# A change to a kernel

A Trainium2 kernel in Tile. Each change is traced through the code before it is run; then its result is given, and at the end why.

## The inputs

From the reference program:

~~~python
D_MODEL = 1024
BATCH = 1
SEQ = 2048
DEPTH = 2
N_A_LAYERS = DEPTH // 2
N_B_LAYERS = DEPTH - N_A_LAYERS
HEAD_DIM = 128
GDN_HEADS = D_MODEL // HEAD_DIM
GDN_DK = HEAD_DIM
GDN_DV = HEAD_DIM
GDN_WIDTH = GDN_HEADS * HEAD_DIM
CONV_K = 4
CHUNK = 64
FOX_HEADS = D_MODEL // HEAD_DIM
FOX_WIDTH = FOX_HEADS * HEAD_DIM
Q_BLOCK = 128
EPS = 1e-6
kernel_name = "yoco_gdn_fox_hybrid"
_drawn_inputs = setup_inputs
def setup_inputs(seed: int = 0) -> dict:
    key = jax.random.key(seed)
    ks = jax.random.split(key, 24)
    D, W, H = D_MODEL, GDN_WIDTH, GDN_HEADS
    nA, nB = N_A_LAYERS, N_B_LAYERS
    def nrm(k, shape, fan_in):
        return jax.random.normal(k, shape, jnp.float32) * (fan_in ** -0.5)
    def gain(k, shape):
        return 1.0 + 0.05 * jax.random.normal(k, shape, jnp.float32)
    dt = jnp.exp(jax.random.uniform(ks[5], (nA, H), jnp.float32, math.log(1e-3), math.log(1e-1)))
    return {
        "x": jax.random.normal(ks[0], (BATCH, SEQ, D), jnp.float32),
        "gdn_pre_norm": gain(ks[1], (nA, D)),
        "gdn_w_in": nrm(ks[2], (nA, D, 4 * W + 2 * H), D),
        "gdn_conv_w": nrm(ks[3], (nA, CONV_K, 3 * W), CONV_K),
        "gdn_a_log": jnp.log(jax.random.uniform(ks[4], (nA, H), jnp.float32, 1.0, 16.0)),
        "gdn_dt_bias": dt + jnp.log(-jnp.expm1(-dt)),
        "gdn_o_norm": gain(ks[6], (nA, GDN_DV)),
        "gdn_w_out": nrm(ks[7], (nA, W, D), W),
        "gdn_post_norm": gain(ks[8], (nA, D)),
        "kv_norm": gain(ks[9], (D,)),
        "kv_w": nrm(ks[10], (D, 2 * FOX_WIDTH + FOX_HEADS), D),
        "kv_forget_bias": 1.0 + 0.5 * jax.random.normal(ks[11], (FOX_HEADS,), jnp.float32),
        "kv_k_norm": gain(ks[12], (HEAD_DIM,)),
        "fox_pre_norm": gain(ks[13], (nB, D)),
        "fox_w_in": nrm(ks[14], (nB, D, 2 * FOX_WIDTH), D),
        "fox_q_norm": gain(ks[15], (nB, HEAD_DIM)),
        "fox_w_out": nrm(ks[16], (nB, FOX_WIDTH, D), FOX_WIDTH),
        "fox_post_norm": gain(ks[17], (nB, D)),
    }
def setup_inputs(seed=0):
    import zlib
    import numpy as np
    out = dict(_drawn_inputs(seed))
    spreads = {}
    factors = {'kv_k_norm': 3.379, 'fox_q_norm': 3.12}
    for name, (base, spread) in spreads.items():
        noise = np.random.default_rng([zlib.crc32(name.encode()), seed]).standard_normal(out[name].shape)
        drawn = base * np.exp(spread * noise) if base else spread * noise
        out[name] = __import__('jax').numpy.asarray(drawn.astype(out[name].dtype))
    for name, factor in factors.items():
        out[name] = (out[name] * factor).astype(out[name].dtype)
    return out
~~~

## The kernel

This version passes the check below. Parts that the changes do not touch are left out, as marked.

~~~python
import math
from contextlib import ExitStack
import concourse.bass as bass
import concourse.tile as tile
from concourse import mybir
from concourse.masks import make_identity
from concourse._compat import with_exitstack
F32 = mybir.dt.float32
F32R = mybir.dt.float32r
BF16 = mybir.dt.bfloat16
I32 = mybir.dt.int32
AF = mybir.ActivationFunctionType
ALU = mybir.AluOpType
PSUM = bass.MemoryType.PSUM
DRAM = bass.MemoryType.DRAM
P = 128
L = 2048
D = 1024
H = 8
KT = D // P
EPS = 1e-6
# ... lines 22 to 26 left out
C_KVN = 105
C_FPN = 113
C_KN = 121
C_QN = 122
def f(ap):
    return ap.bitcast(F32)
class K:
    pass
def setup(k, ins):
    nc, cp = k.nc, k.cp
    k.ident = cp.tile([P, P], F32, name="ident")
# ... lines 38 to 44 left out
    sb0 = sp.enter_context(k.tc.tile_pool(name="sb0", bufs=1, side="left"))
# ... lines 46 to 52 left out
    rows = sb0.tile([P, P], F32, name="rows")
# ... lines 54 to 61 left out
    k.cols = cp.tile([P, P], F32, name="cols")
    with k.tc.tile_pool(name="ps0", bufs=1, space=PSUM) as pp:
        pt = pp.tile([P, P], F32, name="pt0")
# ... lines 65 to 69 left out
    k.qns = cp.tile([P, 1], F32, name="qns")
    nc.vector.tensor_scalar(out=k.qns, in0=k.cols[:, C_QN:C_QN + 1], scalar1=SCALE, scalar2=None, op0=ALU.mult)
def softplus(k, pool, t, shape, nm):
    nc = k.nc
    def tl(s):
        return pool.tile(shape, F32, tag="sp_" + s, name=f"sp_{s}_{nm}")
    a = tl("a")
    nc.vector.scalar_tensor_tensor(out=a, in0=t, scalar=-1.0, in1=t, op0=ALU.mult, op1=ALU.max)
    e = tl("e")
    nc.scalar.activation(e, a, AF.Exp, scale=-1.0)
    u = tl("u")
    nc.vector.tensor_scalar(out=u, in0=e, scalar1=1.0, scalar2=None, op0=ALU.add)
    lnu = tl("l")
    nc.scalar.activation(lnu, u, AF.Ln)
    d = tl("d")
    nc.vector.tensor_scalar(out=d, in0=u, scalar1=1.0, scalar2=None, op0=ALU.subtract)
    z = tl("z")
    nc.vector.tensor_scalar(out=z, in0=d, scalar1=0.0, scalar2=None, op0=ALU.is_equal)
    nc.vector.tensor_tensor(out=d, in0=d, in1=z, op=ALU.add)
    r = tl("r")
    nc.vector.reciprocal(r, d)
    nc.vector.tensor_tensor(out=r, in0=r, in1=lnu, op=ALU.mult)
    nc.vector.tensor_tensor(out=r, in0=r, in1=z, op=ALU.add)
    nc.vector.tensor_tensor(out=r, in0=r, in1=e, op=ALU.mult)
    sp = tl("o")
    nc.vector.scalar_tensor_tensor(out=sp, in0=t, scalar=0.0, in1=r, op0=ALU.max, op1=ALU.add)
    return sp
def rsqrt(k, out, x, n):
    k.nc.gpsimd.tensor_tensor(out=out, in0=x, in1=k.mhalf[:, :n], op=ALU.pow)
def split(k, hi, lo, src, eng=None):
    i = k.nc.scalar.copy(hi, src)
    (eng or k.nc.vector).tensor_tensor(out=lo, in0=src, in1=f(hi), op=ALU.subtract)
    return i.ins
def mm3(nc, out, ah, al, bh, bl, start, stop):
# ... lines 104 to 110 stand in the diff
    U = G * CH
    def pool(st, name, bufs, side, **kw):
        return st.enter_context(tc.tile_pool(name=name, bufs=bufs, side=side, **kw))
    c1 = pool(chain, "gc1", 1, "left")
    c2 = pool(chain, "gc2", 2, "left")
    ps = pool(chain, "gcs", 2, "left", space=PSUM)
    pd = pool(chain, "gcd", 2, "left", space=DRAM)
    p1 = pool(proj_, "gp1", 1, "right")
    p2 = pool(proj_, "gp2", 2, "right")
    pm = pool(proj_, "gpm", 2, "right", space=PSUM)
    pq = pool(proj_, "gpq", 2, "right", space=PSUM)
    w_in = ins["gdn_w_in"][0]
    x = ins["x"][0]
    wab = p1.tile([P, KT, P], F32R, name="wab")
    wab_f = p1.tile([P, KT, 16], F32, name="wab_f")
    wz = p1.tile([P, P], F32, name="wab_z")
    nc.gpsimd.memset(wz, 0.0)
    nc.gpsimd.tensor_copy(wab, wz.unsqueeze(1).to_broadcast([P, KT, P]))
    nc.sync.dma_start(wab_f, w_in[:, 4 * D:4 * D + 16].rearrange("(t p) c -> p t c", p=P))
    nc.scalar.copy(wab[:, :, 0:16], wab_f)
    nc.vector.tensor_tensor(out=wab[:, :, 16:32], in0=wab_f, in1=f(wab[:, :, 0:16]), op=ALU.subtract)
    dtb = p1.tile([P, H], F32, name="dtb")
    nc.sync.dma_start(dtb, ins["gdn_dt_bias"].to_broadcast([P, H]))
    alog = p1.tile([P, H], F32, name="alog")
    nc.sync.dma_start(alog, ins["gdn_a_log"].to_broadcast([P, H]))
    negA = p1.tile([P, H], F32, name="negA")
    nc.scalar.activation(negA, alog, AF.Exp)
    nc.vector.tensor_scalar(out=negA, in0=negA, scalar1=-1.0, scalar2=None, op0=ALU.mult)
    halo = p1.tile([P, 24, 3], F32, name="halo")
    nc.gpsimd.memset(halo, 0.0)
    S = c1.tile([P, H, P], F32, name="S")
    nc.gpsimd.memset(S, 0.0)
    Tn = c1.tile([P, U, 64], F32, name="Tn")
    nc.gpsimd.memset(Tn, 0.0)
    NB = 4 * U
    NG = P // NB
    NS = 32 // NG
    unit = c1.tile([P, NS, 32], F32, name="unit")
    nc.gpsimd.memset(unit, 0.0)
    for cg in range(NG):
        un = unit[cg * NB:(cg + 1) * NB]
        nc.gpsimd.affine_select(out=un, in_=un, pattern=[[-NG, NS], [1, 32]], compare_op=ALU.not_equal,
# ... lines 153 to 158 stand in the diff
        nc.sync.dma_start(w_d[ct, 0], f(wh))
        nc.sync.dma_start(w_d[ct, 1], f(wl))
    def bc(ap, n):
        return ap.unsqueeze(1).to_broadcast([ap.shape[0], n, ap.shape[-1]])
    def prep(qt):
        t0 = qt * TB
        q_ = f"q{qt}"
        xts = []
        xss = p2.tile([P, 4], F32, tag="xss", name=f"xss_{q_}")
        for tt in range(4):
            xt = p2.tile([P, D], F32, tag="x", bufs=4, name=f"x_{q_}_{tt}")
            with tc.high_priority() if qt == 0 else ExitStack():
                nc.sync.dma_start(xt, x[t0 + tt * P:t0 + (tt + 1) * P, :])
            junk = p1.tile([P, D], BF16, tag="junk", name=f"jx_{q_}_{tt}")
            nc.scalar.activation(junk, xt, AF.Square, accum_out=xss[:, tt:tt + 1])
            xts.append(xt)
        if qt == 0:
            for ct, pool_, tag, shape in ((H, c1, "Ai", [P, 32, 32]), (0, c2, "attn", [P, U, P])):
                wr = pool_.tile(shape, F32, tag=tag, name=f"wr0_{ct}").rearrange("p a b -> p (a b)")
                first[ct] = wr = wr.rearrange("p (t c) -> p t c", c=P)
                nc.sync.dma_start(wr, w_in[:, ct * P:(ct + 1) * P].rearrange("(t p) c -> p t c", p=P))
        xrs = p2.tile([P, 4], F32, tag="xrs", name=f"xrs_{q_}")
        step = 1 if qt == 0 else 4
        for tt in range(0, 4, step):
            some = slice(tt, tt + step)
            nc.vector.tensor_scalar(out=xss[:, some], in0=xss[:, some], scalar1=1.0 / D, scalar2=EPS, op0=ALU.mult,
                                    op1=ALU.add)
            rsqrt(k, xrs[:, some], xss[:, some], step)
        for tt in range(4):
# ... lines 188 to 190 left out
        def turn(kt):
            pt = pm.tile([P, TB], F32, tag="tr", name=f"ptx_{q_}_{kt}")
            for tt in range(4):
                nc.tensor.transpose(out=pt[:, tt * P:(tt + 1) * P], in_=xts[tt][:, kt * P:(kt + 1) * P],
                                    identity=k.ident)
            g = k.cols[:, C_PRE + kt:C_PRE + kt + 1]
            nc.scalar.activation(xh[kt], pt, AF.Copy, scale=g)
            nc.vector.scalar_tensor_tensor(out=xl[kt], in0=pt, scalar=g, in1=f(xh[kt]),
                                           op0=ALU.mult, op1=ALU.subtract)
        def decay():
# ... lines 201 to 222 left out
            gh = p2.tile([P, CH, H], F32R, tag="gh", name=f"gh_{q_}")
            nc.vector.tensor_copy(gh, g)
            gl = p2.tile([P, CH, H], F32R, tag="gl", name=f"gl_{q_}")
            nc.vector.tensor_tensor(out=gl, in0=g, in1=f(gh), op=ALU.subtract)
            pg = pq.tile([P, 2, CH * H], F32, tag="kkq", name=f"pg_{q_}")
# ... lines 228 to 238 left out
            return beta, gh, gl, eg, neg
        if qt > 0:
            for kt in range(KT):
                turn(kt)
            return [xh, xl, *decay()]
        state = [xh, xl]
        turns.extend((lambda kt=kt: turn(kt)) for kt in range(KT))
        turns.append(lambda: state.extend(decay()))
        return state
    def project(qt, hg, state, tiles):
        xh, xl = state[:2]
        q_ = f"q{qt}"
        gn = f"{q_}g{hg}"
        kqs, vRs, kds, late = [], [], [], []
        At = c2.tile([P, U, P], F32, tag="At", name=f"At_{gn}")
        attn = c2.tile([P, U, P], F32, tag="attn", name=f"attn_{gn}")
        zT = c2.tile([P, G, TB], F32, tag="zT", name=f"zT_{gn}")
        rq = c2.tile([P, U], F32, tag="rq", name=f"rq_{gn}")
        brk2 = c2.tile([P, U], F32, tag="brk2", name=f"brk2_{gn}")
        def wsplit(col, nm):
            ct = col // P
            wh = p2.tile([P, KT, P], F32R, tag="wh", bufs=4, name=f"wh_{nm}")
            wl = p2.tile([P, KT, P], F32R, tag="wl", bufs=4, name=f"wl_{nm}")
# ... lines 262 to 267 stand in the diff
            else:
                wr = p2.tile([P, D], F32, tag="x", bufs=4, name=f"wr_{nm}").rearrange("p (t c) -> p t c", c=P)
                nc.sync.dma_start(wr, w_in[:, col:col + P].rearrange("(t p) c -> p t c", p=P))
            nc.scalar.copy(wh, wr)
            for i in range(0, KT, 2):
                nc.gpsimd.tensor_tensor(out=wl[:, i:i + 2], in0=wr[:, i:i + 2], in1=f(wh[:, i:i + 2]), op=ALU.subtract)
            kept.append((ct, wh, wl))
            if len(kept) > 2:
                keep()
            return wh, wl
        def proj(col, nm):
            wh, wl = wsplit(col, nm)
            pp = pm.tile([P, TB], F32, tag="mm", name=f"pp_{nm}")
            if turns:
                turns.pop(0)()
            for kt in range(KT):
                if len(turns) > 1:
                    turns.pop(0)()
                mm3(nc, pp, wh[:, kt, :], wl[:, kt, :], xh[kt], xl[kt], kt == 0, kt == KT - 1)
                if kt == 6 and len(pend) > 1:
                    pend.pop(0)()
                yield
            if turns:
                turns.pop(0)()
            return pp
        def decays(h, E):
            rg = p1.tile([P, 2, CH, P], F32R, tag="rg", name=f"rg_{q_}_{h}")
# ... lines 295 to 304 left out
        for hl in range(G):
            h = hg * G + hl
            us = slice(hl * CH, (hl + 1) * CH)
            kq = c2.tile([P, CH, 2, P], F32, tag="kq", bufs=4, name=f"kq_{q_}_{h}")
# ... lines 309 to 339 left out
                    th = p2.tile([P, TB], F32, tag="th", bufs=3, name=f"th_{nm}")
# ... lines 341 to 349 left out
                        pt = pm.tile([P, CH, P], F32, tag="tr", name=f"pt_{nm}")
# ... lines 351 to 354 left out
                                junk = p2.tile([P, P], BF16, tag="junk2", name=f"j_{nm}_{c}")
# ... lines 356 to 388 left out
        for hl in range(G):
# ... lines 390 to 393 left out
            th = p2.tile([P, TB], F32, tag="th", bufs=3, name=f"thz_{q_}_{h}")
# ... lines 395 to 428 left out
        px = ps.tile([P, U, 32], F32, tag="sc", name=f"px_{gn}")
# ... lines 430 to 438 left out
        py = ps.tile([P, U, 32], F32, tag="sc", name=f"py_{gn}")
# ... lines 440 to 480 left out
                R = c2.tile([P, P], F32, tag="R", bufs=3, name=f"R_{un}")
# ... lines 482 to 513 left out
            s1 = c1.tile([P, U], F32, tag="s1", name=f"s1_{gn}")
# ... lines 515 to 517 left out
            s2 = c1.tile([P, U], F32, tag="s2", name=f"s2_{gn}")
            rsqrt(k, s2, s1, U)
            nc.vector.tensor_tensor(out=s2, in0=s2, in1=rq, op=ALU.mult)
        for hl in range(G):
# ... lines 522 to 535 left out
    pend = []
    state = prep(0)
    sides = []
# ... lines 539 to 554 left out
H_LAG = 3
def weave(main, sides, to_end=False):
# ... lines 557 to 569 left out
class Wout:
    def __init__(self, k, nm, oT_d, st, side, raw=None):
        self.k, self.nm, self.oT = k, nm, oT_d
        self.p2 = st.enter_context(k.tc.tile_pool(name=nm + "2", bufs=2, side=side))
        self.raw = raw or (lambda name: self.p2.tile([P, D], F32, tag="wr", bufs=3, name=name))
        self.two = []
    def open2(self, st, side):
        tc, nm = self.k.tc, self.nm
        self.p1 = st.enter_context(tc.tile_pool(name=nm + "1", bufs=1, side=side))
        self.py = st.enter_context(tc.tile_pool(name=nm + "y", bufs=2, side=side))
        self.pm = st.enter_context(tc.tile_pool(name=nm + "m", bufs=4, side=side, space=PSUM))
    def weights(self, w, post, ahead=()):
        k, nm, p1 = self.k, self.nm, self.p1
        nc = k.nc
        self.wh, self.wl = [t[0] for t in ahead], [t[1] for t in ahead]
        for kt in range(len(ahead), KT):
# ... lines 586 to 597 left out
        k, p2, nc = self.k, self.p2, self.k.nc
# ... lines 599 to 605 left out
    def run(self, res, out, rstd=None):
        k, nm, py, wh, wl, pb = self.k, self.nm, self.py, self.wh, self.wl, self.pb
        nc = k.nc
        def sums(tt):
            return [self.pm.tile([P, 512], F32, tag="mm", name=f"pp{nm}_{tt}_{hf}") for hf in range(2)]
# ... lines 611 to 613 left out
        def finish(tt, pps):
            n = f"{nm}_{tt}"
            rows = slice(tt * P, (tt + 1) * P)
            xr = py.tile([P, D], F32, tag="xr", name="xr" + n)
            nc.sync.dma_start(xr, res[rows, :])
            ss = py.tile([P, 2], F32, tag="ss", name="ss" + n)
            y = py.tile([P, D], F32, tag="y", name="y" + n)
            for hf in range(2):
                cs = slice(hf * 512, hf * 512 + 512)
                nc.scalar.activation(y[:, cs], pps[hf], AF.Square, accum_out=ss[:, hf:hf + 1])
            s1 = py.tile([P, 1], F32, tag="s1", name="s1" + n)
            nc.vector.tensor_tensor(out=s1, in0=ss[:, 0:1], in1=ss[:, 1:2], op=ALU.add)
            nc.vector.tensor_scalar(out=s1, in0=s1, scalar1=1.0 / D, scalar2=EPS, op0=ALU.mult, op1=ALU.add)
            rs = py.tile([P, 1], F32, tag="rs", name="rs" + n)
            rsqrt(k, rs, s1, 1)
            for hf in range(2):
                cs = slice(hf * 512, hf * 512 + 512)
                nc.vector.scalar_tensor_tensor(out=y[:, cs], in0=pps[hf], scalar=rs, in1=pb[:, cs],
                                               op0=ALU.mult, op1=ALU.mult)
                add = nc.gpsimd if tt < L // P - 1 or rstd is not None else nc.vector
                add.tensor_tensor(out=y[:, cs], in0=y[:, cs], in1=xr[:, cs], op=ALU.add)
                nc.sync.dma_start(out[rows, cs], y[:, cs])
            if rstd is not None:
                for hf in range(2):
                    nc.scalar.activation(xr[:, hf * 512:hf * 512 + 512], y[:, hf * 512:hf * 512 + 512], AF.Square,
                                         accum_out=ss[:, hf:hf + 1])
                nc.vector.tensor_tensor(out=s1, in0=ss[:, 0:1], in1=ss[:, 1:2], op=ALU.add)
                nc.vector.tensor_scalar(out=s1, in0=s1, scalar1=1.0 / D, scalar2=EPS, op0=ALU.mult, op1=ALU.add)
                rsqrt(k, rstd[:, tt:tt + 1], s1, 1)
        early = 5
        two = [(self.two[tt], sums(tt)) for tt in range(2)]
        for kt in range(early):
            for t in two:
                for hf in range(2):
                    product(t, kt, hf)
                    yield
        for tt in range(L // P):
            t = two[tt] if tt < 2 else (self.load(tt), sums(tt))
            for hf in range(2):
                for kt in range(early if tt < 2 else 0, KT):
                    product(t, kt, hf)
                    yield
            if tt > 0:
# ... lines 657 to 820 stand in the diff
        self.k = k
        self.pa = st.enter_context(k.tc.tile_pool(name="aa", bufs=2, side="right"))
    def run(self, dram, oT_d, stl, str_, w_out, then):
        k, pa = self.k, self.pa
        kT_d, qT_d, v_d, z_d, c_d = dram
        nc, tc = k.nc, k.tc
        NT = L // P
        p1 = stl.enter_context(tc.tile_pool(name="a1", bufs=1, side="left"))
        p2 = stl.enter_context(tc.tile_pool(name="a2", bufs=2, side="left"))
        pv = str_.enter_context(tc.tile_pool(name="a3", bufs=2, side="right"))
        pp_o = str_.enter_context(tc.tile_pool(name="ao", bufs=2, side="right", space=PSUM))
        pp_t = str_.enter_context(tc.tile_pool(name="at", bufs=3, side="right", space=PSUM))
        pp_s = str_.enter_context(tc.tile_pool(name="as", bufs=3, side="right", space=PSUM))
        self.ahead = []
        self.raw = lambda name: p2.tile([P, 2, D], F32, tag="cd", name=name)[:, 0]
        def ahead():
            def half(pool, tag, w, bufs=None):
                nn[0] += 1
                kw = {"bufs": bufs} if bufs else {}
                return pool.tile([P, w], F32R, tag=tag, name=f"wa{nn[0]}", **kw)[:, 0:512]
            nn = [0]
            for kt in range(KT):
                if kt % 2 == 0:
                    wr = p2.tile([P, 2, D], F32, tag="cd", name=f"wra{kt}")
                    nc.sync.dma_start(wr, w_out[kt * P:(kt + 2) * P, :].rearrange("(t p) c -> p t c", p=P))
# ... lines 846 to 976 left out
                    nm = p2.tile([P, 1], F32, tag="nm", name="nm" + n2)
# ... lines 978 to 989 left out
            pt = pp_t.tile([P, 512], F32, tag="pt", name=f"pt{n}")
# ... lines 991 to 993 left out
            ph = pv.tile([P, 512], F32R, tag="ph", bufs=A_AHEAD + 2, name=f"ph{n}")
# ... lines 995 to 1028 left out
        for i, (h, g, j) in enumerate(steps):
# ... lines 1030 to 1043 left out
            if i > len(steps) - A_LEAD and (i - len(steps) + A_LEAD) % 2 == 1:
                next(out_w, None)
# ... lines 1046 to 1050 left out
            ph, pl, cs = ws[i]
            vh, vl = vals[h, j // 4]
            vs = slice(j % 4 * P, j % 4 * P + P)
            mm3(nc, po[:, cs], vh[:, vs], vl[:, vs], ph[:, cs], pl[:, cs], j == 0, j == 4 * g + 3)
            if j == 4 * g + 3:
                ot = pv.tile([P, 512], F32, tag="ot", name=f"ot{h}_{g}")
                nc.vector.tensor_tensor(out=ot, in0=po, in1=gT, op=ALU.mult)
                nc.sync.dma_start(oT_d[h, :, g * 512:g * 512 + 512], ot)
A_LEAD = 22
A_KV = {"k": 5, "v": 6}
A_AHEAD = 3
@with_exitstack
def tile_yoco(ctx, tc, *args):
    ins = dict(zip(_INS, args[:-1]))
    out = args[-1]
    k = K()
    k.nc, k.tc = tc.nc, tc
    k.cp = ctx.enter_context(tc.tile_pool(name="const", bufs=1, side="left"))
    dp = ctx.enter_context(tc.tile_pool(name="dram", bufs=1, space=DRAM))
# ... lines 1070 to 1075 stand in the diff
    chain, proj_, wo, sa, ar, sb, al, ar2, wf, wf2 = (ExitStack() for _ in range(10))
    w1 = []
# ... lines 1078 to 1111 stand in the diff
            w2.append(Wout(k, "wf", o2, wf, "left", at.raw))
        w2[0].two.append(w2[0].load(len(w2[0].two)))
    at.run(dram, o2, al, ar2, ins["fox_w_out"][0], load_w2)
    w2 = w2[0]
    ar2.close()
    w2.open2(wf2, "right")
    w2.weights(ins["fox_w_out"][0], ins["fox_post_norm"], at.ahead)
    for _ in w2.run(h_d, out[0]):
        pass
    wf2.close()
    ar.close()
    wf.close()
    al.close()
_INS = ["x", "gdn_pre_norm", "gdn_w_in", "gdn_conv_w", "gdn_a_log", "gdn_dt_bias", "gdn_o_norm", "gdn_w_out",
        "gdn_post_norm", "kv_norm", "kv_w", "kv_forget_bias", "kv_k_norm", "fox_pre_norm", "fox_w_in", "fox_q_norm",
        "fox_w_out", "fox_post_norm"]
_OUTS = [((1, L, D), "float32")]
def kernel(**inputs):
# ... lines 1130 to 1136 left out
    for name in _INS:
        a = _np.ascontiguousarray(inputs[name])
        arrays[f"in_{name}_dram"] = a
        args.append(nc.dram_tensor(f"in_{name}_dram", a.shape, _mybir.dt.from_np(a.dtype), kind="ExternalInput").ap())
    for i, (shape, dtype) in enumerate(_OUTS):
        dt = _mybir.dt.from_np(_np.dtype(dtype))
        args.append(nc.dram_tensor(f"out_{i}_dram", shape, dt, kind="ExternalOutput").ap())
# ... lines 1144 to 1147 left out
~~~

## The check

Each version is built for the chip and then run in the instruction-level simulator with its race detector on. The run must end, and the outputs must be finite and agree with the reference within bounds. A version can fail by a data race, a semaphore race, a deadlock, NaN or inf, wrong values, a read of memory that it has not written, or a refusal by the build. The simulator fills memory that was never written with NaN and refuses most reads of bytes that still belong to an earlier tile. Tile gives a tile its slot at its first write; tiles of one tag take their slots in the order in which the code first writes them, while other ready work may be reordered; a deadlock over slots is found when the kernel is built.

## Change 1, to the kernel above

~~~diff
--- before.py
+++ after.py
@@ -104,7 +104,7 @@
     nc.tensor.matmul(out, ah, bh, start=start, stop=False)
     nc.tensor.matmul(out, ah, bl, start=False, stop=False)
     nc.tensor.matmul(out, al, bh, start=False, stop=stop)
-def gdn(k, ins, oT_d, chain, proj_, after_proj):
+def gdn(k, ins, oT_d, chain, proj_, after_proj, wg_d):
     nc, tc = k.nc, k.tc
     NQ, TB, CH = 4, 512, 4
     G = 2
@@ -153,6 +153,19 @@
                                 fill=1.0, base=-cg, channel_multiplier=0)
     w_d = pool(chain, "gwd", 1, "left", space=DRAM).tile([32, 2, P, KT, P], F32, name="w_d")
     kept = []
+    gained = [(i, kt) for i in range(4) for kt in range(KT)]
+    count = [0]
+    def gain():
+        count[0] += 1
+        if count[0] % 3 or not gained:
+            return
+        i, kt = gained.pop(0)
+        wn, base, col = (("kv_w", 0, C_KVN), ("fox_w_in", 0, C_FPN), ("kv_w", D, C_KVN), ("fox_w_in", D, C_FPN))[i]
+        w = ins[wn] if wn == "kv_w" else ins[wn][0]
+        wr = p2.tile([P, D], F32, tag="x", bufs=4, name=f"wgr{i}_{kt}")
+        nc.sync.dma_start(wr, w[kt * P:(kt + 1) * P, base:base + D])
+        nc.scalar.activation(wr, wr, AF.Copy, scale=k.cols[:, col + kt:col + kt + 1])
+        nc.sync.dma_start(wg_d[i, kt], wr)
     turns, first = [], {}
     def keep():
         ct, wh, wl = kept.pop(0)
@@ -262,6 +275,7 @@
             if qt > 0:
                 nc.sync.dma_start(f(wh), w_d[ct, 0])
                 nc.sync.dma_start(f(wl), w_d[ct, 1])
+                gain()
                 return wh, wl
             if ct in first:
                 wr = first.pop(ct)
@@ -657,164 +671,300 @@
                 finish(*last)
             last = (tt, t[1])
         finish(*last)
-FORGET = 11
+PRODUCTS = ("P1", "P6", "P7", "P5", "P2", "P4", "P3")
 class Shared:
-    def __init__(self, k, ins, dram, st):
+    KINDS = ("k", "q", "v", "z")
+    BLOCKS = (((0, 0), (1, 1)), ((2, 2), (3, 0), (4, 1)), ((5, 2), (6, 0), (7, 1)))
+    def __init__(self, k, ins, dram, wg_d, st):
         tc = k.tc
-        self.k, self.ins = k, ins
+        self.k, self.ins, self.wg = k, ins, wg_d
         self.kT, self.qT, self.v, self.z, self.c = dram
+        self.a1 = st.enter_context(tc.tile_pool(name="sA", bufs=1, side="left"))
         self.p1 = st.enter_context(tc.tile_pool(name="s1", bufs=1, side="left"))
         self.p2 = st.enter_context(tc.tile_pool(name="s2", bufs=2, side="left"))
         self.ph = st.enter_context(tc.tile_pool(name="sh", bufs=2, side="left", space=PSUM))
-        self.hT = {}
+        self.rows = {}
+        self.quads = {}
     def open2(self, st):
         tc = self.k.tc
-        self.q1 = st.enter_context(tc.tile_pool(name="t1", bufs=1, side="right"))
-        self.q2 = st.enter_context(tc.tile_pool(name="t2", bufs=2, side="right"))
-        self.pm = st.enter_context(tc.tile_pool(name="tm", bufs=2, side="right", space=PSUM))
-        self.pr = st.enter_context(tc.tile_pool(name="tr", bufs=2, side="right", space=PSUM))
-    def hprep(self, tb, h_d):
+        def pool(name, bufs, **kw):
+            return st.enter_context(tc.tile_pool(name=name, bufs=bufs, side="right", **kw))
+        self.rw = pool("tw", 3)
+        self.tt = pool("tt", 1)
+        self.rg = pool("tg", 3)
+        self.a2 = pool("tA", 1)
+        self.q1 = pool("t1", 1)
+        self.q2 = pool("t2", 2)
+        self.py = pool("ty", 3, space=PSUM)
+        self.px = pool("tx", 3, space=PSUM)
+    def prep(self, p, slot, h_d):
         k, p1, p2 = self.k, self.p1, self.p2
         nc = k.nc
-        hh = p2.tile([P, KT, 512], F32R, tag="hh", name=f"hh{tb}")
-        hl = p2.tile([P, KT, 512], F32R, tag="hl", name=f"hl{tb}")
-        for i in range(4):
-            tt = tb * 4 + i
-            ht = p2.tile([P, D], F32, tag="ht", name=f"ht{tt}")
+        q = {}
+        for i in range(2):
+            tt = 2 * p + i
+            ht = p2.tile([P, D], F32, tag="ht", bufs=1, name=f"ht{tt}")
             nc.sync.dma_start(ht, h_d[tt * P:(tt + 1) * P, :])
             nc.vector.tensor_scalar(out=ht, in0=ht, scalar1=k.hrs[:, tt:tt + 1], scalar2=None, op0=ALU.mult)
             for kg in range(2):
-                pt = self.ph.tile([P, 4, P], F32, tag="ht", name=f"pth{tt}_{kg}")
+                pt = self.ph.tile([P, 4, P], F32, tag="tr", name=f"pth{tt}_{kg}")
                 for j in range(4):
                     kt = kg * 4 + j
                     nc.tensor.transpose(out=pt[:, j, :], in_=ht[:, kt * P:(kt + 1) * P], identity=k.ident)
-                dh = hh[:, kg * 4:kg * 4 + 4, i * P:(i + 1) * P]
-                nc.scalar.copy(dh, pt)
-                nc.vector.tensor_tensor(out=hl[:, kg * 4:kg * 4 + 4, i * P:(i + 1) * P], in0=pt, in1=f(dh),
-                                        op=ALU.subtract)
+                q[i, kg] = p2.tile([P, 4, P], F32, tag=f"q{i}{kg}", name=f"q{p}_{i}{kg}")
+                nc.scalar.copy(q[i, kg], pt)
                 yield
-        self.hT[tb] = (hh, hl)
-    KINDS = (("k", "kv_w", 0, C_KVN), ("q", "fox_w_in", 0, C_FPN), ("v", "kv_w", D, C_KVN), ("z", "fox_w_in", D, C_FPN))
-    def wsplit(self, i, half):
+        pool = self.a2 if slot == 2 else self.a1
+        def parts(src, name):
+            hi = pool.tile([P, 4, P], F32R, tag=f"h{name}_{slot}", name=f"h{name}_{p}")
+            lo = pool.tile([P, 4, P], F32R, tag=f"l{name}_{slot}", name=f"l{name}_{p}")
+            split(k, hi, lo, src)
+            self.rows[name, slot] = hi, lo
+        def both(out, a, b, op):
+            nc.gpsimd.tensor_tensor(out=out, in0=a, in1=b, op=op)
+        s1 = p2.tile([P, 4, P], F32, tag="s1", name=f"s1_{p}")
+        both(s1, q[1, 0], q[1, 1], ALU.add)
+        parts(q[0, 0], "P1")
+        yield
+        both(q[1, 0], q[0, 0], q[1, 0], ALU.subtract)
+        both(q[0, 0], s1, q[0, 0], ALU.subtract)
+        parts(q[0, 0], "P6")
+        yield
+        parts(q[1, 0], "P7")
+        yield
+        parts(s1, "P5")
+        yield
+        parts(q[0, 1], "P2")
+        yield
+        parts(q[1, 1], "P4")
+        yield
+        both(q[0, 1], q[0, 1], q[0, 0], ALU.subtract)
+        parts(q[0, 1], "P3")
+        yield
+    def forget_weights(self):
         k = self.k
         nc = k.nc
-        kind, wn, base, gcol = self.KINDS[i // 4]
-        w = self.ins[wn] if wn == "kv_w" else self.ins[wn][0]
-        col = base + (i % 4) * 256
-        nm = f"{kind}{i % 4}_{half}"
-        pool = (self.p1, self.q1)[i % 2] if i else self.p1
-        n = 256 + (H if i == FORGET else 0)
-        wh = pool.tile([P, KT, 256 + H], F32R, tag="wh", name=f"wh_{nm}")[:, :, 0:n]
-        wl = pool.tile([P, KT, 256 + H], F32R, tag="wl", name=f"wl_{nm}")[:, :, 0:n]
+        self.wf = self.q1.tile([P, 12, P], F32R, name="wf")
+        wz = self.q2.tile([P, 2, 512], F32, tag="cc", bufs=4, name="wfz")
+        nc.gpsimd.memset(wz[:, 0, 0:P], 0.0)
+        nc.gpsimd.tensor_copy(self.wf, wz[:, 0, 0:P].unsqueeze(1).to_broadcast([P, 12, P]))
+        wr = wz[:, 1, 0:12 * H].rearrange("p (t h) -> p t h", h=H)
+        nc.sync.dma_start(wr[:, 0:KT], self.ins["kv_w"][:, 2 * D:2 * D + H].rearrange("(t p) c -> p t c", p=P))
+        for kt in range(KT):
+            nc.vector.tensor_scalar(out=wr[:, kt], in0=wr[:, kt], scalar1=k.cols[:, C_KVN + kt:C_KVN + kt + 1],
+                                    scalar2=None, op0=ALU.mult)
+        nc.vector.tensor_tensor(out=wr[:, KT:12], in0=wr[:, 4:KT], in1=wr[:, 0:4], op=ALU.subtract)
+        nc.scalar.copy(self.wf[:, :, 0:H], wr)
+        nc.vector.tensor_tensor(out=self.wf[:, :, H:2 * H], in0=wr, in1=f(self.wf[:, :, 0:H]), op=ALU.subtract)
+        self.t = self.q1.tile([P, L // P, H], F32, name="ft")
+    def forget(self, p, slot):
+        k, q1 = self.k, self.q1
+        nc = k.nc
+        pf = self.ph.tile([P, 4, P], F32, tag="tr", name=f"pf{p}")
+        for i, terms in enumerate(((("P1", 0), ("P2", 4)), (("P5", 0), ("P4", 8)))):
+            for j, (name, w0) in enumerate(terms):
+                for kt in range(4):
+                    for n, part in enumerate(self.rows[name, slot]):
+                        nc.tensor.matmul(pf[:, i], self.wf[:, w0 + kt], part[:, kt], start=i + j + kt + n == 0,
+                                         stop=j + kt + n == 5, skip_group_check=True)
+        fT = q1.tile([32, 2, P], F32, tag="fT", name=f"fT{p}")
+        nc.vector.tensor_copy(fT, pf[0:32, 0:2])
+        yield
+        pf2 = self.ph.tile([P, 4, P], F32, tag="tr", name=f"pg{p}")
+        for i in range(2):
+            nc.tensor.transpose(out=pf2[:, i, 0:32], in_=fT[:, i], identity=k.ident[0:32, 0:32])
+        f2 = q1.tile([P, 2, 2 * H], F32, tag="f2", name=f"f2{p}")
+        nc.vector.tensor_copy(f2, pf2[:, 0:2, 0:2 * H])
+        nc.vector.tensor_tensor(out=self.t[:, 2 * p:2 * p + 2], in0=f2[:, :, 0:H], in1=f2[:, :, H:2 * H], op=ALU.add)
+    def raw(self, g):
+        kind, j = g % 8 // 2, g % 2
         for hf in range(2):
-            wr = self.p1.tile([P, KT // 2, 256 + H], F32, tag="wr", name=f"wr_{nm}_{hf}")[:, :, 0:n]
-            nc.sync.dma_start(wr, w[hf * 512:hf * 512 + 512, col:col + n].rearrange("(t p) c -> p t c", p=P))
-            for j in range(KT // 2):
-                kt = hf * KT // 2 + j
-                g = k.cols[:, gcol + kt:gcol + kt + 1]
-                nc.scalar.activation(wh[:, kt], wr[:, j], AF.Copy, scale=g)
-                nc.vector.scalar_tensor_tensor(out=wl[:, kt], in0=wr[:, j], scalar=g, in1=f(wh[:, kt]),
-                                               op0=ALU.mult, op1=ALU.subtract)
-        return wh, wl
-    def run(self, half, first):
+            w = self.rw.tile([P, 4, 2, 256], F32, tag="w", name=f"w{g}_{hf}")
+            self.k.nc.sync.dma_start(w.rearrange("p t a b -> p t (a b)"),
+                                     self.wg[kind, hf * 4:hf * 4 + 4, :, j * 512:j * 512 + 512].rearrange("t p c -> p t c"))
+            self.quads[g, hf] = w
+    def sums(self, g, i):
+        lo, hi = self.quads[g, 0], self.quads[g, 1]
+        T = self.quads
+        a, b = {1: (lo[:, :, 1], lo[:, :, 0]), 2: (hi[:, :, 1], T.get((g, "T1"))), 3: (hi[:, :, 1], lo[:, :, 1]),
+                4: (hi[:, :, 0], T.get((g, "T2")))}[i]
+        t = T[g, f"T{i}"] = T[g, "T2"] if i == 4 else self.tt.tile([P, 4, 256], F32, tag=f"T{i}", name=f"T{g}_{i}")
+        self.k.nc.gpsimd.tensor_tensor(out=t, in0=a, in1=b, op=ALU.subtract)
+    def columns(self, g, name):
+        src = {"P1": lambda: self.quads[g, 0][:, :, 0], "P2": lambda: self.quads[g, 1][:, :, 0],
+               "P3": lambda: self.quads[g, 1][:, :, 1], "P4": lambda: self.quads[g, "T4"],
+               "P5": lambda: self.quads[g, "T1"], "P6": lambda: self.quads[g, "T2"],
+               "P7": lambda: self.quads[g, "T3"]}[name]()
+        hi = self.rg.tile([P, 4, 256], F32R, tag="gh", name=f"gh{g}_{name}")
+        lo = self.rg.tile([P, 4, 256], F32R, tag="gl", name=f"gl{g}_{name}")
+        split(self.k, hi, lo, src)
+        return hi, lo
+    def run(self, h_d):
         k, q2 = self.k, self.q2
         nc = k.nc
-        last = None
-        if half == 0:
-            self.t = self.q1.tile([P, L // P, H], F32, name="ft")
-        for i in range(16):
-            kind, cp_ = self.KINDS[i // 4][0], i % 4
-            wh, wl = first if i == 0 else self.wsplit(i, half)
-            pts = [None]
-            def project(tp, kind=kind, cp_=cp_, wh=wh, wl=wl, i=i):
-                n = f"{kind}{cp_}_{tp}"
-                hh, hl = self.hT[tp // 2]
-                if i == FORGET:
-                    pp = [self.pr.tile([P, 256 + H], F32, tag=f"tr{j}", name=f"pp{n}_{j}") for j in range(2)]
+        NG = 8 * len(self.BLOCKS)
+        work = [(g, name) for g in range(NG) for name in PRODUCTS]
+        ready = []
+        ahead = 2
+        pend = []
+        def tick():
+            for e in list(pend):
+                e[0] -= 1
+                if e[0] < 0:
+                    pend.remove(e)
+                    e[1]()
+        self.raw(0)
+        for i in (1, 2, 3):
+            self.sums(0, i)
+        for n in range(ahead):
+            ready.append(self.columns(*work[n]))
+        self.forget_weights()
+        later = []
+        for n, (g, name) in enumerate(work):
+            b, gi = g // 8, g % 8
+            pairs = self.BLOCKS[b]
+            pi = n % 7
+            if pi == 0:
+                cc, X, Y = {}, {}, {}
+                if g + 1 < NG:
+                    self.raw(g + 1)
+                self.sums(g, 4)
+            if g + 1 < NG and pi in (2, 4, 5):
+                self.sums(g + 1, {2: 1, 4: 2, 5: 3}[pi])
+            if n + ahead < len(work):
+                ready.append(self.columns(*work[n + ahead]))
+            bh, bl = ready.pop(0)
+            for p, slot in pairs:
+                ah, al = self.rows[name, slot]
+                nm = f"{g}_{p}"
+                if name == "P1":
+                    X[p] = self.px.tile([P, 2, 256], F32, tag="X", name=f"X{nm}")
+                    cc[p] = q2.tile([P, 2, 512], F32, tag="cc", bufs=4, name=f"cc{nm}")
+                elif name == "P7":
+                    Y[p] = self.py.tile([P, 2, 256], F32, tag="Y", name=f"Y{nm}")
+                R = X[p][:, int(name == "P6")] if name in ("P1", "P6", "P2") else Y[p][:, int(name in ("P5", "P3"))]
+                first = name in ("P1", "P7")
+                last = name in ("P2", "P6", "P4", "P3")
+                for kt in range(4):
+                    for j, (a, w) in enumerate(((ah, bh), (ah, bl), (al, bh))):
+                        nc.tensor.matmul(R, a[:, kt], w[:, kt], start=first and kt + j == 0,
+                                         stop=last and kt + j == 5, skip_group_check=True)
+                c = cc[p]
+                c11, c12, c21, c22 = (c[:, i, j * 256:j * 256 + 256] for i in range(2) for j in range(2))
+                if name in ("P1", "P2"):
+                    nc.scalar.copy(c11, R)
                 else:
-                    pp = self.pm.tile([P, 2, 2, P], F32, tag="mm", name="pp" + n)
-                for j in range(2):
-                    ts_ = slice((tp % 2 * 2 + j) * P, (tp % 2 * 2 + j + 1) * P)
-                    dst = pp[j] if i == FORGET else pp[:, j].rearrange("p a b -> p (a b)")
-                    for kt in range(KT):
-                        mm3(nc, dst, hh[:, kt, ts_], hl[:, kt, ts_], wh[:, kt], wl[:, kt], kt == 0, kt == KT - 1)
-                return pp
-            def finish(tp, pp, kind=kind, cp_=cp_, pts=pts, i=i):
-                n = f"{kind}{cp_}_{tp}"
-                if kind in "kq":
-                    ss = q2.tile([P, 4], F32, tag="kss", name="kss" + n)
-                    for i in range(4):
-                        junk = q2.tile([P, P], BF16, tag="junk2", name=f"j{n}_{i}")
-                        nc.scalar.activation(junk, pp[:, i // 2, i % 2], AF.Square, accum_out=ss[:, i:i + 1])
-                    nc.vector.tensor_scalar(out=ss, in0=ss, scalar1=1.0 / P, scalar2=EPS, op0=ALU.mult, op1=ALU.add)
-                    rs = q2.tile([P, 4], F32, tag="krs", name="krs" + n)
-                    rsqrt(k, rs, ss, 4)
-                    kn = q2.tile([P, 4, P], F32, tag="vt", name="kn" + n)
-                    for i in range(4):
-                        nc.vector.tensor_scalar(out=kn[:, i], in0=pp[:, i // 2, i % 2], scalar1=rs[:, i:i + 1],
-                                                scalar2=None, op0=ALU.mult)
-                    if tp % 2 == 0:
-                        pts[0] = [self.pr.tile([P, 512], F32, tag=f"tr{i}", name=f"ptr{n}_{i}") for i in range(2)]
-                    for i in range(4):
-                        o = (tp % 2 * 2 + i // 2) * P
-                        nc.tensor.transpose(out=pts[0][i % 2][:, o:o + P], in_=kn[:, i], identity=k.ident)
-                    if tp % 2 == 1:
-                        for i in range(2):
-                            kt_ = q2.tile([P, 512], F32, tag="kt", name=f"kt{n}_{i}")
-                            gain = k.cols[:, C_KN:C_KN + 1] if kind == "k" else k.qns
-                            nc.scalar.activation(kt_, pts[0][i], AF.Copy, scale=gain)
-                            dst = self.kT if kind == "k" else self.qT
-                            nc.sync.dma_start(dst[cp_ * 2 + i, :, (tp - 1) * 256:(tp + 1) * 256], kt_)
+                    dst, src = {"P6": (c12, c11), "P7": (c21, c12), "P5": (c22, c21), "P4": (c21, c21), "P3": (c12, c12)}[name]
+                    nc.vector.tensor_tensor(out=dst, in0=src, in1=R, op=ALU.add)
+                if name == "P3":
+                    self.finish(g, p, c, pend)
+                tick()
+            if b + 1 < len(self.BLOCKS):
+                nxt = self.BLOCKS[b + 1]
+                if b == 0:
+                    if gi == 1 and pi == 0:
+                        later = [self.prep(*nxt[0], h_d)]
+                    if gi == 1:
+                        next(later[0], None)
+                    if gi == 2:
+                        next(later[0], None)
+                    soon = nxt[1:]
                 else:
-                    vt = q2.tile([P, 2, 2 * P], F32, tag="vt", name="vt" + n)
-                    if i != FORGET:
-                        ppf = pp.rearrange("p j a b -> p j (a b)")
-                    if i == FORGET:
-                        for j in range(2):
-                            nc.scalar.copy(vt[:, j], pp[j][:, 0:256])
-                            nc.vector.tensor_copy(self.t[:, tp * 2 + j], pp[j][:, 256:256 + H])
-                    elif kind == "v":
-                        nc.scalar.copy(vt, ppf)
-                    else:
-                        th = q2.tile([P, 2, 2 * P], F32, tag="th", name="th" + n)
-                        nc.scalar.activation(th, ppf, AF.Tanh, scale=0.5)
-                        nc.vector.scalar_tensor_tensor(out=vt, in0=th, scalar=1.0, in1=ppf, op0=ALU.add, op1=ALU.mult)
-                    dst = self.v if kind == "v" else self.z
-                    nc.sync.dma_start(dst[tp * 256:tp * 256 + 256, cp_ * 256:cp_ * 256 + 256]
-                                      .rearrange("(j p) c -> p j c", p=P), vt)
-            for tp in range(half * 4, half * 4 + 4):
-                pp = project(tp)
-                if last is not None:
-                    last[0](*last[1:])
-                    if i == FORGET + 1 and tp == L // P // 2 - 4:
-                        self.gates()
-                last = (finish, tp, pp)
-        last[0](*last[1:])
+                    soon = nxt
+                if gi == 6 and pi == 0:
+                    later = [self.prep(p, s, h_d) for p, s in soon]
+                if gi == 6 and pi < 4:
+                    for x in later[:2]:
+                        next(x, None)
+                if gi == 7:
+                    for x in later[:2]:
+                        next(x, None)
+                    if pi == 6 and len(later) > 2:
+                        for _ in range(4 + 7):
+                            next(later[2])
+            if gi in (1, 3) and pi in (0, 2, 4) and pi // 2 < len(pairs) and gi == 1:
+                fg = self.forget(*pairs[pi // 2])
+                next(fg)
+                pend.append([3, lambda fg=fg: next(fg, None)])
+            if b == 2 and gi == 3 and pi == 0:
+                self.gates()
+        while pend:
+            tick()
+    def finish(self, g, p, c, pend):
+        k, q2 = self.k, self.q2
+        nc = k.nc
+        kind, j = self.KINDS[g % 8 // 2], g % 2
+        n = f"{g}_{p}"
+        flat = c.rearrange("p a b -> p (a b)")
+        if kind in "kq":
+            c8 = flat.rearrange("p (a d) -> p a d", d=P)
+            sq = self.q1.tile([P, 8, P], F32, tag="sq", name="sq" + n)
+            nc.scalar.activation(sq, c8, AF.Square)
+            ss = q2.tile([P, 8], F32, tag="kss", name="kss" + n)
+            nc.vector.tensor_reduce(out=ss, in_=sq, axis=mybir.AxisListType.X, op=ALU.add)
+            nc.vector.tensor_scalar(out=ss, in0=ss, scalar1=1.0 / P, scalar2=EPS, op0=ALU.mult, op1=ALU.add)
+            rs = q2.tile([P, 8], F32, tag="krs", name="krs" + n)
+            rsqrt(k, rs, ss, 8)
+            nc.vector.tensor_tensor(out=c8, in0=c8, in1=rs.unsqueeze(2).to_broadcast([P, 8, P]), op=ALU.mult)
+            gain = k.cols[:, C_KN:C_KN + 1] if kind == "k" else k.qns
+            dst = self.kT if kind == "k" else self.qT
+            def turn(hh):
+                pt = self.ph.tile([P, 4, P], F32, tag="tr", name=f"ptr{n}_{hh}")
+                for i in range(4):
+                    h, t = i // 2, i % 2
+                    nc.tensor.transpose(out=pt[:, i], in_=c8[:, 4 * t + 2 * hh + h], identity=k.ident)
+                kt_ = q2.tile([P, 2, 256], F32, tag="kt", name=f"kt{n}_{hh}")
+                nc.scalar.activation(kt_.rearrange("p a b -> p (a b)"), pt.rearrange("p a b -> p (a b)"), AF.Copy,
+                                     scale=gain)
+                h0 = 4 * j + 2 * hh
+                nc.sync.dma_start(dst[h0:h0 + 2, :, p * 256:p * 256 + 256].rearrange("h p t -> p h t"), kt_)
+            pend.append([5, lambda: turn(0)])
+            pend.append([6, lambda: turn(1)])
+            return
+        if kind == "z":
+            th = self.q1.tile([P, 8, P], F32, tag="sq", name="th" + n).rearrange("p a d -> p (a d)")
+            nc.scalar.activation(th, flat, AF.Tanh, scale=0.5)
+            nc.vector.scalar_tensor_tensor(out=flat, in0=th, scalar=1.0, in1=flat, op0=ALU.add, op1=ALU.mult)
+        dst = self.v if kind == "v" else self.z
+        nc.sync.dma_start(dst[p * 256:p * 256 + 256, j * 512:j * 512 + 512].rearrange("(t p) c -> p t c", p=P), c)
     def gates(self):
-        k, p1, t = self.k, self.q1, self.t
+        k, t = self.k, self.t
         nc = k.nc
         NT = L // P
-        fb = p1.tile([P, H], F32, name="fb")
+        class Slices:
+            def __init__(s):
+                s.n = 0
+            def tile(s, shape, dt, tag=None, name=None):
+                if s.n % 8 == 0:
+                    s.big = self.q2.tile([P, 2, 512], F32, tag="cc", bufs=4, name=f"small{s.n}").rearrange("p a b -> p (a b)")
+                w = 1
+                for e in shape[1:]:
+                    w *= e
+                ap = s.big[:, s.n % 8 * P:s.n % 8 * P + w]
+                s.n += (w + P - 1) // P
+                return ap if len(shape) == 2 else ap.rearrange("p (a b) -> p a b", b=shape[2])
+        pool = Slices()
+        fb = self.q1.tile([P, H], F32, name="fb")
         nc.sync.dma_start(fb, self.ins["kv_forget_bias"].rearrange("(a h) -> a h", a=1).to_broadcast([P, H]))
         nc.vector.tensor_tensor(out=t, in0=t, in1=fb.unsqueeze(1).to_broadcast([P, NT, H]), op=ALU.add)
         nc.vector.tensor_scalar(out=t, in0=t, scalar1=-1.0, scalar2=None, op0=ALU.mult)
-        nlf = softplus(k, p1, t, [P, NT, H], "f")
-        pc = self.pr.tile([P, 2, NT * H], F32, tag="tr0", name="pc")
+        nlf = softplus(k, pool, t, [P, NT, H], "f")
+        pc = self.ph.tile([P, 4, P], F32, tag="tr", name="pc")
         nf = nlf.rearrange("p a b -> p (a b)")
         nc.tensor.matmul(pc[:, 0], k.tri, nf, start=True, stop=True)
         nc.tensor.matmul(pc[:, 1], k.ones, nf, start=True, stop=True)
-        cc = p1.tile([P, 2, NT, H], F32, tag="cc", name="cc")
-        nc.vector.tensor_copy(cc.rearrange("p k a b -> p k (a b)"), pc)
-        car = p1.tile([P, NT, H], F32, tag="car", name="car")
+        cc = pool.tile([P, 2 * NT, H], F32).rearrange("p (k a) b -> p k a b", k=2)
+        nc.vector.tensor_copy(cc.rearrange("p k a b -> p k (a b)"), pc[:, 0:2])
+        car = pool.tile([P, NT, H], F32)
         nc.vector.memset(car[:, 0], 0.0)
         for tt in range(1, NT):
             nc.vector.tensor_tensor(out=car[:, tt], in0=car[:, tt - 1], in1=cc[:, 1, tt - 1], op=ALU.add)
-        cn = p1.tile([P, H, NT], F32, tag="cn", name="cn")
+        cn = pool.tile([P, H, NT], F32)
         nc.vector.tensor_tensor(out=cn.rearrange("p h t -> p t h"), in0=car, in1=cc[:, 0], op=ALU.add)
-        pcT = self.pr.tile([P, P], F32, tag="tr1", name="pcT")
-        nc.tensor.transpose(out=pcT, in_=cn.rearrange("p a b -> p (a b)"), identity=k.ident)
-        cT = p1.tile([P, P], F32, tag="cT", name="cT")
-        nc.vector.tensor_copy(cT, pcT)
+        pcT = self.ph.tile([P, 4, P], F32, tag="tr", name="pcT")
+        nc.tensor.transpose(out=pcT[:, 0], in_=cn.rearrange("p a b -> p (a b)"), identity=k.ident)
+        cT = pool.tile([P, P], F32)
+        nc.vector.tensor_copy(cT, pcT[:, 0])
         nc.sync.dma_start(self.c.rearrange("h (t p) -> (h t) p", p=P), cT)
 class Attention:
     def __init__(self, k, st):
@@ -1070,6 +1220,7 @@
     setup(k, ins)
     oT = dp.tile([H, P, L], F32, name="oT_d")
     h_d = dp.tile([L, D], F32, name="h_d")
+    wg_d = dp.tile([4, KT, P, D], F32, name="wg_d")
     dram = (dp.tile([H, P, L], F32, name="kT_d"), dp.tile([H, P, L], F32, name="qT_d"), dp.tile([L, D], F32, name="v_d"),
             dp.tile([L, D], F32, name="z_d"), dp.tile([H, L], F32, name="c_d"))
     o2 = dp.tile([H, P, L], F32, name="o2_d")
@@ -1078,34 +1229,29 @@
     def open_w1():
         w1.append(Wout(k, "wg", oT, wo, "right"))
         w1[0].open2(wo, "right")
-    sides = gdn(k, ins, oT, chain, proj_, open_w1)
+    sides = gdn(k, ins, oT, chain, proj_, open_w1, wg_d)
     w1[0].weights(ins["gdn_w_out"][0], ins["gdn_post_norm"])
     k.hrs = k.cp.tile([P, L // P], F32, name="hrs")
     steps = w1[0].run(ins["x"][0], h_d, k.hrs)
     done = weave(steps, sides)
     chain.close()
-    sh = Shared(k, ins, dram, sa)
-    halves = (x for tb in range(2) for x in sh.hprep(tb, h_d))
-    ready = [2 * KT * (i + H_LAG) + j * KT for i in range(8) for j in range(2)]
+    sh = Shared(k, ins, dram, wg_d, sa)
+    parts = (x for p, slot in sh.BLOCKS[0] for x in sh.prep(p, slot, h_d))
+    ready = [2 * KT * (i + H_LAG) + j * KT for i in range(4) for j in range(2)]
+    ready = ready[0:4] + [ready[3] + 8 + 2 * i for i in range(7)] + ready[4:8] + [ready[7] + 8 + 2 * i for i in range(7)]
     for _ in steps:
         done += 1
         if ready and done >= ready[0]:
             ready.pop(0)
-            next(halves)
-    for _ in halves:
+            next(parts)
+    for _ in parts:
         pass
-    first = sh.wsplit(0, 0)
     wo.close()
-    at = Attention(k, ar)
     sh.open2(sb)
-    sh.run(0, first)
-    first = sh.wsplit(0, 1)
-    for tb in (2, 3):
-        for _ in sh.hprep(tb, h_d):
-            pass
-    sh.run(1, first)
+    sh.run(h_d)
     sb.close()
     sa.close()
+    at = Attention(k, ar)
     w2 = []
     def load_w2(at):
         if not w2:
~~~

### Trace

1. Hunks in order.
 - `gdn` gains `wg_d`. The new `gain()` uses p2 tag `x` (4 slots), one load, one scaled Copy and one store to `wg_d[i, kt]`. It is called in `wsplit` when `qt > 0`.
 - `Shared` is rewritten as a one-level Strassen-Winograd product. Its tags include `h*/l*` rows, `ht` (bufs=1), `q00..q11`, `s1`, `w`, `T1..T3`, `gh/gl`, `cc`, and PSUM `tr` (2), `X` (3), `Y` (3).
 - `forget`, `finish` and `gates` move onto these pools.
 - `tile_yoco` adds `wg_d`, gives the prologue 22 thresholds, makes one `run`, and opens `Attention` after `sa.close()`.

2. Are all 32 slabs of `wg_d` written before `raw` reads them? `w_d` has 32 column tiles, so three later quarters give 96 calls of `wsplit`. `count[0] % 3` lets 32 through, which equals `len(gained)` = 4 × 8. The order kv_w 0, fox 0, kv_w D, fox D equals KINDS k, q, v, z. An `x` tile in `gain` is loaded, scaled and stored at once. For `qt > 0`, `prep` finishes its turns before returning, so no half-used `x` tile straddles a gain. The count closes it.

3. Prologue. `prep` yields 4 times in the transposes and 7 times in the parts, 11 per pair, and 22 for BLOCKS[0]. `ready` has 4 + 7 + 4 + 7 = 22 entries. Tile tt=2 had threshold 16·(2+3) = 80 before. It now sits behind the entry 92, so it comes later, never before `h_d` is written. Here `parts` runs the pairs one after the other, so `ht` with one slot is used strictly in turn: ht0 with both halves, then ht1.

4. Space after `open2`, in bytes per partition.
 - Left: rows 2 × 28672, q 16384, s1 4096, ht 4096, which is 81920.
 - Right: w 24576, T 12288, gh/gl 24576, slot-2 rows 28672, q1 about 11936, q2 about 20608, which is 122656.
 - The sum is 204576 against about 212,800, leaving about 8,200 for constants. The printed constants are about 0.5 KiB each; lines 38 to 44 are left out, so the total cannot be finished. Nothing printed exceeds it.
 - PSUM is 2 + 3 + 3 = 8 banks.

5. Column buffers. `sums(g, 4)` overwrites T2 with T4 at pi=0. P6, which reads T2, is work index 1 and its columns were made at pi=6 of the previous g (or before the loop for g=0). T1 of g+1 is written at pi=2, after P5's columns at pi=1. T2 of g+1 is written at pi=4, after P4's columns at pi=3. T3 of g+1 is written at pi=5, after P7's columns at pi=0. Tag `w` has three slots: `raw(g+1)` at pi=0 needs the slots of (g-1, 1), last read at pi=4 of g-1, and of (g, 0), whose readers T1, T3 and P1 are already traced. No cycle here.

6. The next block's `prep`. Can two `prep` generators share a one-slot `ht`? In block 0 at gi=6, pi=0, `later = [self.prep(p, s, h_d) for p, s in soon]` with `soon = nxt[1:]`, which is pairs 3 and 4. Then `for x in later[:2]: next(x, None)` runs both to their first yield:
 - prep(3): `ht6` is loaded and scaled; `pth6_0` is filled by four transposes and copied; yield inside the kg loop.
 - prep(4): `ht8` is loaded and scaled; `pth8_0` is filled by transposes of `ht8`; yield.
 At pi=1, prep(3) resumes with `pth6_1`, whose transposes read the upper half of `ht6`.

7. Following the slots of step 6. `ht` is `bufs=1`, so the DMA that first writes `ht8` must wait until `ht6` is released. The last accessors of `ht6` are the transposes into `pth6_1`. `pth6_1` has tag `tr`, and the code writes `pth8_0` of that tag before it. First writes of one tag keep code order, so `pth6_1` waits for `pth8_0`. `pth8_0` reads scaled `ht8`.
 The cycle is ht8 → release of ht6 → pth6_1 → pth8_0 → ht8. The second bank of `tr` does not help, because order holds `pth6_1` back, not bank count. Other ready work may move, but none of these four is ready. The q tags have two slots, which suits two generators; `ht` alone has one. Block 1 repeats the pattern with pairs 5 and 6.

8. Row slots. The parts order P1, P6, P7, P5, P2, P4, P3 equals PRODUCTS. At gi=7 each part is rewritten after the same-pi products are traced, so nothing is overwritten early in program order.

9. Arithmetic of the recombination. After P6, c12 = P1 + P6. After P7, c21 = c12 + P7. P5 gives c22 = c21 + P5, correct. P4 uses Y[0] with `first` false, so it adds onto P7: the Trainium skill's PSUM page says a matmul without `first_mm` adds where the bit is set, and P7's start=True set those bits. Thus R = P7 + P4. The table entry `"P4": (c21, c21)` gives c21 = P1 + P6 + 2·P7 + P4, where P1 + P6 + P7 + P4 is wanted (T4 = B21 − T2 already carries the sign). `"P3": (c12, c12)` with R = P5 + P3 is correct. So one quadrant of every k, q, v and z block would be wrong, had the kernel run.

10. `gates`: eight softplus tiles fill one `cc` slab of 8 × 128 floats; cc, car, cn and cT take 2 + 1 + 1 + 1 slices of a second. All fit, and no slice is reused.

11. Weighing. Two faults are found. The slot cycle of step 7 does not depend on timing and is met while the build places tiles, before any value exists. The doubled P7 of step 9 would show only in a run. The forecast is a deadlock over the single `ht` slot, with wrong values behind it.

Verdict before the run: it deadlocks (chance of passing: 2 in 100).

### Result

The version deadlocked.

~~~text
DeadlockException: Deadlock detected!
Tile ht8_17357 (needed by I-17358, InstDMACopy from kernel.py::707) is waiting for a slot of tag 'ht' of pool 's2' (bufs=1); all of that tag's slots are held by ht6_17347.
Tile T9_1_18009 (needed by I-18010, InstTensorTensor from kernel.py::792) is waiting for a slot of tag 'T1' of pool 'tt' (bufs=1); all of that tag's slots are held by T8_1_17704.
Tile w10_0_18257 (needed by I-18258, InstDMACopy from kernel.py::783) is waiting for a slot of tag 'w' of pool 'tw' (bufs=3); all of that tag's slots are held by w8_1_17613, w9_0_17912, w9_1_17914.
Tile gh8_P5_17966 (needed by I-17968, InstTensorCopy from kernel.py::100) is waiting for a slot of tag 'gh' of pool 'tg' (bufs=3); all of that tag's slots are held by gh8_P1_17826, gh8_P6_17864, gh8_P7_17917.
If the tiles on a line above must be live at the same time, raise bufs= for their tag or give some of them another tag.
  line 1290, in kernel: with _tile.TileContext(nc) as tc:
~~~

## Trying a fix

Step 7 holds: `ht8` waits for the one `ht` slot, held by `ht6`; T9_1, w10_0 and gh8_P5 stall behind it. Each generator must finish its transposes before the next starts, without spending SBUF. Step 9's P4 is also mended, and `gates`, which closes another cycle, moves.

~~~diff
--- before.py
+++ after.py
@@ -855,5 +855,5 @@
                     nc.scalar.copy(c11, R)
                 else:
-                    dst, src = {"P6": (c12, c11), "P7": (c21, c12), "P5": (c22, c21), "P4": (c21, c21), "P3": (c12, c12)}[name]
+                    dst, src = {"P6": (c12, c11), "P7": (c21, c12), "P5": (c22, c21), "P4": (c21, c12), "P3": (c12, c12)}[name]
                     nc.vector.tensor_tensor(out=dst, in0=src, in1=R, op=ALU.add)
                 if name == "P3":
@@ -875,6 +875,6 @@
                     later = [self.prep(p, s, h_d) for p, s in soon]
                 if gi == 6 and pi < 4:
-                    for x in later[:2]:
-                        next(x, None)
+                    for _ in range(2):
+                        next(later[pi // 2], None)
                 if gi == 7:
                     for x in later[:2]:
@@ -887,5 +887,5 @@
                 next(fg)
                 pend.append([3, lambda fg=fg: next(fg, None)])
-            if b == 2 and gi == 3 and pi == 0:
+            if b == 2 and gi == 3 and pi == 2:
                 self.gates()
         while pend:
~~~

Four yields for each of the first two generators still precede gi=7, now in turn. P4 adds P7 + P4 to c12 = P1 + P6. At pi=0, `gates` put `pcT` ahead of pending `ptr` transposes whose `cc` slots its slabs need; by pi=2 all six ticks have emptied `pend`, and the second slab can reuse the first's slot. No bytes are added. The left-out constants and the untested three-pair blocks remain the risk; a pass is likely. Chance of passing: 80 in 100.

The patched version passed the check.

The pass confirms the three hunks together; it was not run on a chip. No run tested a hunk alone, so the need to mend P4 and to move `gates` rests on the code. The patch cures the `ht` cycle and gives up the alternation of the two generators' transposes; `gates` is traced two products later. By the code two `ht` slots would also break that cycle, at 4096 of the about 8,200 bytes that step 4 leaves for the constants; whether that fits rests on left-out lines.

## Why change 1 failed

The deciding rule, that first writes of one tag keep code order, comes from the stated check; the message names waiting tiles, their tags and the holders of the slots, and the link through `tr` comes from the code. Before the change `ht` had two slots and one generator ran at a time.

The same rule governs `gates`: a slab must not need a slot whose last reader is queued, in another tag's order, behind a tile of `gates` that itself waits for that slab.

On a chip. The build stops while the instructions are being ordered, so no program exists and nothing reaches a chip.

The trace in hindsight. The trace's forecast was right, and steps 6 and 7 decided it. Step 4 is false in "about 0.5 KiB each": `qns` is 4 bytes and `hrs` 64 per partition. Steps 2 and 4 lean partly on left-out lines.

Step 9's doubled P7 holds by the code, though no run showed it. The patched version adds the sum P7 + P4 to `c12` instead.

Step 10 counted slices only. In block 2 at `gi == 3`, `pi == 0`, all four `cc` slots belong to tiles whose last `ptr` transposes come after `pc`, and `pc` needs a slab from `cc`. By the code that is a second slot cycle; no run reported it, and the patched version avoids it.

To carry over. When generators are advanced in turn, check each tag that they share: a tile still to be read after a yield closes a cycle if that read waits, for instance in another tag's order, behind a tile that needs the same slot. Another slot breaks the cycle, and so does an order in which the read comes first.
